# A change to a kernel

A Trainium2 kernel in raw Bass. Each change is traced through the code before it is run; then its result is given, and at the end why.

## The inputs

From the reference program:

~~~python
D_MODEL = 2048
BATCH = 1
SEQ = 512
DEPTH = 1
DEC_BATCH = 8
DEC_SEQ = 8
PAST_LEN = 2048
PAGE_SIZE = 128
HEAD_DIM_A = 64
N_HEADS_A = D_MODEL // 128
N_KV_A = N_HEADS_A // 4
GROUP_A = N_HEADS_A // N_KV_A
WINDOW = 128
ATTN_BLOCK = 128
N_HEADS_R = 8
DK_R = D_MODEL // (4 * N_HEADS_R)
DV_R = 2 * DK_R
RET_CHUNK = 128
PEER_HEADS = 8
N_KEYS = 128
N_EXPERTS = N_KEYS * N_KEYS
PEER_TOPK = 16
D_KEY = 256
D_KEY_HALF = D_KEY // 2
PEER_BLOCK = 128
PLE_DIM = 256
ROPE_THETA = 10000.0
EPS = 1e-6
NEG_INF = -1e30
IN_SIZES = (N_HEADS_A * HEAD_DIM_A, N_KV_A * HEAD_DIM_A, N_KV_A * HEAD_DIM_A,
            N_HEADS_R * DK_R, N_HEADS_R * DK_R, N_HEADS_R * DV_R, N_HEADS_R * DV_R,
            D_MODEL, D_MODEL)
IN_COLS = sum(IN_SIZES)
kernel_name = "hybrid_swa_retention_peer_step"
_drawn_inputs = setup_inputs
def setup_inputs(seed: int = 0) -> dict:
    key = jax.random.key(seed)
    ks = jax.random.split(key, 24)
    f = jnp.float32
    nrm = lambda k, shape, s=1.0: jax.random.normal(k, shape, f) * s
    gain = lambda k, shape: 1.0 + 0.02 * jax.random.normal(k, shape, f)
    return {
        "x_prompt": nrm(ks[0], (BATCH, SEQ, D_MODEL)),
        "x_sample": nrm(ks[1], (DEC_BATCH, DEC_SEQ, D_MODEL)),
        "cache_k_win": nrm(ks[2], (DEPTH, DEC_BATCH, WINDOW, N_KV_A, HEAD_DIM_A)),
        "cache_v_win": nrm(ks[3], (DEPTH, DEC_BATCH, WINDOW, N_KV_A, HEAD_DIM_A)),
        "state_ret": nrm(ks[4], (DEPTH, DEC_BATCH, N_HEADS_R, DK_R, DV_R)),
        "p_prompt": nrm(ks[5], (DEPTH, BATCH, SEQ, PLE_DIM)),
        "p_sample": nrm(ks[6], (DEPTH, DEC_BATCH, DEC_SEQ, PLE_DIM)),
        "ln1": gain(ks[7], (DEPTH, D_MODEL)),
        "w_in": nrm(ks[8], (DEPTH, D_MODEL, IN_COLS), D_MODEL ** -0.5),
        "attn_sinks": nrm(ks[9], (DEPTH, N_HEADS_A), 0.5),
        "ln_ret": gain(ks[10], (DEPTH, N_HEADS_R * DV_R)),
        "w_branch_attn": nrm(ks[11], (DEPTH, N_HEADS_A * HEAD_DIM_A, D_MODEL), (N_HEADS_A * HEAD_DIM_A) ** -0.5),
        "w_branch_ret": nrm(ks[12], (DEPTH, N_HEADS_R * DV_R, D_MODEL), (N_HEADS_R * DV_R) ** -0.5),
        "w_out": nrm(ks[13], (DEPTH, D_MODEL, D_MODEL), D_MODEL ** -0.5),
        "ln2": gain(ks[14], (DEPTH, D_MODEL)),
        "w_peer_query": nrm(ks[15], (DEPTH, D_MODEL, PEER_HEADS * D_KEY), D_MODEL ** -0.5),
        "peer_sub_keys": nrm(ks[16], (DEPTH, 2, N_KEYS, D_KEY_HALF), D_KEY_HALF ** -0.5),
        "peer_u": nrm(ks[17], (DEPTH, N_EXPERTS, D_MODEL), D_MODEL ** -0.5),
        "peer_v": nrm(ks[18], (DEPTH, N_EXPERTS, D_MODEL), PEER_HEADS ** -0.5),
        "ln_ple": gain(ks[19], (DEPTH, D_MODEL)),
        "w_ple_gate": nrm(ks[20], (DEPTH, D_MODEL, D_MODEL), D_MODEL ** -0.5),
        "w_ple_proj": nrm(ks[21], (DEPTH, PLE_DIM, D_MODEL), PLE_DIM ** -0.5),
        "ln_final": gain(ks[22], (D_MODEL,)),
    }
def setup_inputs(seed=0):
    import zlib
    import numpy as np
    out = dict(_drawn_inputs(seed))
    spreads = {}
    factors = {'attn_sinks': 31.979, 'ln_ret': 11.412, 'ln_ple': 200.0, 'ln_final': 22.543, 'ln2': 9.599}
    for name, (base, spread) in spreads.items():
        noise = np.random.default_rng([zlib.crc32(name.encode()), seed]).standard_normal(out[name].shape)
        drawn = base * np.exp(spread * noise) if base else spread * noise
        out[name] = __import__('jax').numpy.asarray(drawn.astype(out[name].dtype))
    for name, factor in factors.items():
        out[name] = (out[name] * factor).astype(out[name].dtype)
    return out
~~~

## The kernel

This version passes the check below. Parts that the changes do not touch are left out, as marked.

~~~python
from contextlib import ExitStack, contextmanager
import numpy as np
import concourse.bass as bass
from concourse import mybir
F32 = mybir.dt.float32
F32R = mybir.dt.float32r
U32 = mybir.dt.uint32
ALU = mybir.AluOpType
ACT = mybir.ActivationFunctionType
AX = mybir.AxisListType
P = 128
D = 2048
KD = D // P
NP_TOK, NB_S, NS_S = 512, 8, 8
T = NP_TOK + NB_S * NS_S
# ... lines 16 to 18 left out
HA, KVA, DA = 16, 4, 64
HR, DKR, DVR = 8, 64, 128
# ... lines 21 to 33 left out
GRP = 4
NG = NCHUNK // GRP
GT = 48
# ... lines 37 to 43 stand in the diff
N_BLOCKS = B_PG + 36
A_IN, A_BR = 0, N_FEAT
A_O = A_BR + 2 * KD
# ... lines 47 to 52 left out
class Chain:
    def __init__(self, eng, sem):
        self.eng, self.sem, self.n, self.loops = eng, sem, 0, []
    def did(self, ins):
        ins.then_inc(self.sem, 1)
        self.n += 1
    def wait(self, back=0):
        v = self.n - back
        for reg, per in self.loops:
            v = reg * per + v
        self.eng.wait_ge(self.sem, v)
# ... lines 64 to 72 left out
def at_step(base, loops, scale=1):
# ... lines 74 to 79 left out
def build(nc, d, o):
    ctx = ExitStack()
    with ctx:
# ... lines 83 to 90 left out
        def run(start, *items):
            out = []
            for name, shape, dt in items:
                out.append(at(name, shape, dt, start))
                size = 4
                for s in shape[1:]:
                    size *= s
                start += (size + 31) // 32 * 32
            return out, start
        TB = T * 4
        (raw, whi, wlo), e = run(0, ("w_raw", [P, 2, 8, P], F32), ("w_hi", [P, 2, 8, P], F32R),
                                 ("w_lo", [P, 2, 8, P], F32R))
        (ones, ident, swap, iota, lns, ln_ret, sink_q, nsink_q, sink_r, nsink_r, sub_k, cdec, rms_m, rstd), e = run(
            e, ("ones", [P, P], F32), ("ident", [P, P], F32), ("swap", [P, P], F32), ("iota", [P, P], F32),
            ("lns", [P, 4, KD], F32), ("ln_ret_c", [P, HR], F32), ("sink_q", [P, 8, 2], F32),
            ("nsink_q", [P, 8, 2], F32), ("sink_r", [P, 1], F32), ("nsink_r", [P, 1], F32),
            ("sub_k", [P, 2, NK], F32), ("cdec", [P, 2, 4], F32), ("rms_m", [P, T], F32), ("rstd", [P, T], F32))
# ... lines 108 to 110 left out
        rM = rA + KD * TB
        rH = rA + 38 * TB
        rZ = rH + 32 * TB
        x = at("x", [P, KD, T], F32, rX)
        h_hi = at("h_hi", [P, KD, T], F32R, rH)
        h_lo = at("h_lo", [P, KD, T], F32R, rH + KD * TB)
        (sq, hf), _ = run(rZ, ("sq", [P, 2, T], F32), ("hf", [P, 4, T], F32))
        feat = at("feat", [P, N_FEAT, T], F32, rA)
        (cos_t, sin_t, spill), e = run(rA + N_FEAT * TB, ("cos_t", [P, T], F32), ("sin_t", [P, T], F32),
                                       ("spill", [P, 2, T], F32))
# ... lines 121 to 131 stand in the diff
        (s0, intra, intra_s, kb), _ = run(
            rA + VR * TB, ("s0", [P, 2, NB_S, P], F32), ("intra", [P, HR, P], F32),
            ("intra_s", [P, HR, 64], F32), ("kb", [P, 2, NB_S, DKR], F32))
        (gn_d, gn_sq, gn_g, gn_ms, gn_rs), _ = run(
            rZ, ("gn_d", [P, 2, T], F32), ("gn_sq", [P, T], F32), ("gn_g", [P, 2, T], F32), ("gn_ms", [P, T], F32),
            ("gn_rs", [P, T], F32))
        gn_var, gn_root = (rms_m, gn_ms), (rstd, gn_rs)
        (oa_hi, oa_lo, or_hi, or_lo), e = run(rA, ("oa_hi", [P, 8, T], F32R), ("oa_lo", [P, 8, T], F32R),
                                              ("or_hi", [P, 8, T], F32R), ("or_lo", [P, 8, T], F32R))
        (g_ab,), _ = run(e, ("g_ab", [P, 2, 2, T], F32))
        (br_t,), _ = run(rZ, ("br_t", [P, 3, T], F32))
        (qf, work, tv, ti, wv, wi, comb, hot, bv, bi, bab, bf, gij, gmx), _ = run(
            rM, ("qf", [P, 2, T], F32), ("work", [P, TT, NK], F32), ("tv", [P, TT, 16, TOPK], F32),
            ("ti", [P, TT, 16, TOPK], F32), ("wv", [P, TT, TOPK], F32), ("wi", [P, TT, TOPK], U32),
            ("comb", [P, PH, 256], F32), ("hot", [P, P, TOPK], F32), ("bv", [P, TT, PH, TOPK], F32), ("bi", [P, P], U32),
            ("bab", [P, 2, P], U32), ("bf", [P, 2, P], F32), ("gij", [P, TT, 3, P], F32),
            ("gmx", [P, TT, PH], F32))
        (gij_t, oh_cur, oh_j, oh_i), _ = run(
            rZ, ("gij_t", [P, T, 3], F32), ("oh_cur", [P, 2, GT, 3], F32), ("oh_j", [P, 2, 4, P], F32),
            ("oh_i", [P, 2, 4, P], F32))
        g_st = at("g_st", [P, 2, NK, GT], F32, rM)
        (a_hi, a_lo, g_in, gl), _ = run(rM, ("a_hi", [P, 2, GRP, T], F32R), ("a_lo", [P, 2, GRP, T], F32R),
                                        ("g_in", [P, 2, NGT, 2, GT], F32), ("gl", [P, 2, T], F32))
        (af,), _ = run(rZ, ("af", [P, 2, T], F32))
        (p_hi, p_lo, proj, sg), _ = run(rM, ("p_hi", [P, 2, T], F32R), ("p_lo", [P, 2, T], F32R),
                                        ("proj", [P, KD, T], F32), ("sg", [P, 2, T], F32))
        p_raw = at("p_raw", [P, 2, T], F32, rZ + 4 * TB)
        PS = ctx.enter_context(nc.psum_tensor("PS", [P, 8, 512], F32))
# ... lines 160 to 163 left out
        names = """raw0 raw1 hi lo used free_a free_b vt const tab x0 x1 x2 x3 x_again kv0 kv1 s0a s0b gn0 gn1 gab0 gab1 gin0 gin1
            p p_done spill0 spill1 gput0 gput1 out win_out kv_out sp_out chain passed passed_pe passed_act
            sq sqm ms rt hf hhi h_done rot rotf rope tr_a tr_k tr_v trf_a trf_k trf_v
# ... lines 167 to 173 stand in the diff
        block = ctx.enter_context(nc.Block())
        @block.sync
        def _(sp):
            def loads(b0, b1):
                with sp.Fori(0, (b1 - b0) // 2) as i:
                    for u in range(2):
                        sp.wait_ge(s_lo, i * 2 + (b0 + u - 1))
# ... lines 181 to 192 left out
            for u in range(2):
                sp.wait_ge(S[f"spill{u}"], 16 * (N_SPILL // 2))
                sp.wait_ge(S[f"gput{u}"], 16 * (NGT // 2))
                sp.wait_ge(S["s0a" if u == 0 else "s0b"], 64)
                sp.wait_ge(S[f"asp{u}"], 16 * (PRE // 2))
        @block.gpsimd
        def _(pool):
# ... lines 200 to 202 left out
            for dst, name in ((ones, "ones"), (ident, "ident"), (swap, "swap"), (iota, "iota"), (lns, "lns"),
                              (ln_ret, "ln_ret"), (sink_q, "sink_q"), (sink_r, "sink_r"), (sub_k, "sub_k"),
                              (cdec, "cdec")):
                pool.dma_start(dst[:], d[name]).then_inc(const, 16)
            pool.dma_start(o["kc"], d["cache_k"][:, NS_S:]).then_inc(out, 16)
            pool.dma_start(o["vc"], d["cache_v"][:, NS_S:]).then_inc(out, 16)
            with pool.Fori(0, N_SPILL // 2) as i:
                for u in range(2):
                    pool.wait_ge(s_free_b, i * 2 + (u + 1))
                    pool.dma_start(d["spill"][i * 2 + u], spill[:, u]).then_inc(S[f"spill{u}"], 16)
            pool.wait_ge(s_used, B_BR)
# ... lines 214 to 222 stand in the diff
            pool.wait_ge(S["tr_v"], TT)
            pool.dma_start(intra[:], d["intra"]).then_inc(tab, 16)
# ... lines 225 to 234 stand in the diff
                pool.wait_ge(S["st_sf"], 2 * t + 2)
                sem = S["s0a" if t % 2 == 0 else "s0b"]
# ... lines 237 to 242 left out
            pool.wait_ge(S["gn_dd"], 1)
            for h in range(HR):
# ... lines 245 to 250 stand in the diff
                for r in range(2):
                    pool.dma_start(g_ab[:, u, r], d["spill"][u + (GA if r == 0 else GB)]).then_inc(S[f"gab{u}"], 16)
            with pool.Fori(1, KD // 2) as i:
                for u in range(2):
                    pool.wait_ge(S["m_done"], i * 2 + (u - 1))
# ... lines 256 to 260 left out
            def split(b, loops=()):
                pool.wait_ge(s_hi, at_step(b + 1, loops))
                nc.gpsimd.tensor_tensor(wlo[:, b % 2], raw[:, b % 2], whi[:, b % 2].bitcast(F32), ALU.subtract
                                        ).then_inc(s_lo, 1)
            def put(t, loops=()):
                bl, tl = [(r, 4) for r in loops], [(r, 2) for r in loops]
                split(B_U + 2 * t + 2, bl)
                split(B_U + 2 * t + 3, bl)
                pool.wait_ge(s_free_b, at_step(N_SPILL + t + 1, tl))
                pool.dma_start(d["asp"][at_step(t, tl)], gsp[:, t % 2]).then_inc(S[f"asp{t % 2}"], 16)
            pool.wait_ge(s_lo, B_U + 2)
            with pool.Fori(0, PRE_A // 2) as i:
                for u in range(2):
                    put(u, [i])
            with pool.Fori(0, NGT // 2) as i:
                for u in range(2):
# ... lines 277 to 298 stand in the diff
                    gates(i * 2 + u, u)
            acts(PRE - 2, 0)
            acts(PRE - 1, 1)
            gates(PRE // 2, 0)
            pool.wait_ge(S["gl"], PRE + 2)
            gates(PRE // 2 + 1, 1)
            with pool.Fori(PRE // 4 + 1, NCHUNK // 4) as i:
                for u in range(2):
                    pool.wait_ge(S["gl"], i * 4 + 2 * u)
                    gates(i * 2 + u, u)
            pool.wait_ge(s_used, B_PG)
            pool.dma_start(p_raw[:], d["pT"]).then_inc(S["p"], 16)
        @block.scalar
        def _(act):
            def split(b, loops=()):
                act.wait_ge(s_raw[b % 2], at_step(16 * (b // 2 + 1), loops, 8))
                if b >= 2:
                    act.wait_ge(s_used, at_step(b - 1, loops))
                nc.scalar.activation(whi[:, b % 2], raw[:, b % 2], ACT.Copy).then_inc(s_hi, 1)
# ... lines 318 to 323 left out
            def roots(r):
                act.wait_ge(S["ms"], r + 1)
                nc.scalar.activation(rstd[:], rms_m[:], ACT.Sqrt).then_inc(S["rt"], 1)
                if r < 3:
                    with act.Fori(0, KD // 4) as i:
                        for u in range(4):
                            act.wait_ge(S["hf"], i * 4 + (KD * r + u + 1))
                            nc.scalar.activation(h_hi[:, i * 4 + u], hf[:, u], ACT.Copy).then_inc(S["hhi"], 1)
# ... lines 332 to 360 left out
            for tt in range(TT):
                n = ROWS[tt]
                act.wait_ge(S["tr_v"], tt + 1)
                nc.scalar.activation(vr_tok[0:n, tt].rearrange("p (a h) v -> p a (h v)", a=2), PS[0:n, 6:8, :],
                                     ACT.Copy).then_inc(S["trf_v"], 1)
            def exps(n):
                act.wait_ge(S["as_m"], n + 1)
                w = 128 if n % 4 == 0 else 256
                for u in range(2):
                    nc.scalar.activation(sm[:, n % 2, u, 0:w], sm[:, n % 2, u, 0:w], ACT.Exp,
                                         bias=mx[:, n % 2, 2 + u:3 + u],
                                         accum_out=sums[:, n % 2, u:u + 1]).then_inc(S["as_e"], 1)
                    nc.scalar.activation(esink[:, n % 2, u:u + 1], sink_q[:, n // 4, u:u + 1], ACT.Exp,
                                         bias=mx[:, n % 2, 2 + u:3 + u]).then_inc(S["as_e"], 1)
            def copy_pt(n):
# ... lines 376 to 379 left out
                nc.scalar.activation(pT[:, n % 2, 0:k], PS[:, 4 + n % 2, 0:128 * k].rearrange(
                    "p (a b) -> p a b", b=P), ACT.Copy).then_inc(S["as_tc"], 1)
# ... lines 382 to 388 left out
            def exps_s(b):
                act.wait_ge(S["bs_m"], b + 1)
                nc.scalar.activation(sm[:, b % 2, 0, 0:192], sm[:, b % 2, 0, 0:192], ACT.Exp,
                                     bias=mx[:, b % 2, 1:2], accum_out=sums[:, b % 2, 0:1]).then_inc(S["bs_e"], 1)
                nc.scalar.activation(esink[:, b % 2, 0:1], sink_r[:], ACT.Exp,
                                     bias=mx[:, b % 2, 1:2]).then_inc(S["bs_e"], 1)
            def copy_pts(b):
                act.wait_ge(S["bs_t"], b + 1)
                if b >= 2:
                    act.wait_ge(S["bs_o"], b - 1)
                else:
                    act.wait_ge(S["as_o"], 32)
                nc.scalar.activation(pT[:, b % 2, 0], PS[:, 4 + b % 2, 0:P], ACT.Copy).then_inc(S["bs_tc"], 1)
# ... lines 402 to 408 left out
            for n in range(16):
                c, t = n // 4, n % 4
                act.wait_ge(S["rt_o"], n + 1)
                nc.scalar.activation(o_r[:, 2 * t:2 * t + 2, c * P:(c + 1) * P], PS[:, 2:4, 0:P],
                                     ACT.Copy).then_inc(S["ro_c"], 1)
            for t in range(4):
                act.wait_ge(S["st_o"], t + 1)
                nc.scalar.activation(o_r[:, 2 * t:2 * t + 2, NP_TOK:T], PS[:, 2:4, 0:64],
                                     ACT.Copy).then_inc(S["ro_c"], 1)
# ... lines 418 to 423 stand in the diff
                if h >= 1:
                    act.wait_ge(S["gn_vv"], h)
                    nc.scalar.activation(gn_root[(h - 1) % 2][:], gn_var[(h - 1) % 2][:], ACT.Sqrt
                                         ).then_inc(S["gn_rt"], 1)
            def weights(b0, n, loops=()):
                with act.Fori(0, n) as j:
# ... lines 430 to 435 left out
            def gelu_out(t, loops=()):
                if t >= 2:
                    act.wait_ge(S[f"asp{t % 2}"], at_step(16 * (t // 2), loops, 16))
# ... lines 439 to 449 left out
            for tt in range(TT):
                act.wait_ge(S["ft_x"], tt + 1)
                nc.scalar.activation(bv[0:ROWS[tt], tt], bv[0:ROWS[tt], tt], ACT.Exp).then_inc(S["ft_e"], 1)
            plain(PRE_A - 2)
            plain(PRE_A - 1)
            act.sem_inc(S["g_ev"], 2)
            def beside(s, loops=()):
                t = PRE_A + s
                bl, ul = [(r, 4) for r in loops], [(r, 24) for r in loops]
                if s >= 2:
                    act.wait_ge(S[f"gput{s % 2}"], at_step(16, [(r, 1) for r in loops], 16))
                for half in range(2):
                    for n in range(6 * half, 6 * half + 6):
                        act.wait_ge(S["g_mm"], at_step(12 * s + n + 3, ul))
                        nc.scalar.activation(g_st[:, s % 2, :, 4 * n:4 * n + 4],
                                             PS[:, n % 2, :].rearrange("p (t i) -> p i t", t=4), ACT.Copy
                                             ).then_inc(S["g_ev"], 1)
# ... lines 467 to 477 left out
            def chunks(b0, t0, loops=()):
                with act.Fori(0, GRP // 2) as j:
                    for u in range(2):
# ... lines 481 to 484 left out
                        act.wait_ge(S["gl"], at_step(t0 + u + 1, tl))
                        nc.scalar.activation(halves(gl[:, u]), ring_b(u), ACT.Gelu).then_inc(s_free_b, 1)
# ... lines 487 to 494 left out
            with act.Fori(0, KD // 2 - 1) as i:
                for u in range(2):
                    split(B_PG + 6 + 2 * u, [(i, 4)])
                    split(B_PG + 7 + 2 * u, [(i, 4)])
                    act.wait_ge(S["pas"], i * 2 + (u + 1))
                    nc.scalar.activation(halves(sg[:, u]), ring_b(u), ACT.Sigmoid).then_inc(s_free_b, 1)
            for n in (KD - 2, KD - 1):
# ... lines 502 to 505 left out
                act.wait_ge(S["pas"], n + 1)
                nc.scalar.activation(halves(sg[:, n % 2]), ring_b(n), ACT.Sigmoid).then_inc(s_free_b, 1)
            act.wait_ge(S["pas"], KD + 2)
            norm(3)
        @block.vector
        def _(dve):
            ch = Chain(dve, S["chain"])
            v = nc.vector
            def split(b, loops=()):
                dve.wait_ge(s_hi, at_step(b + 1, loops))
                v.tensor_tensor(wlo[:, b % 2], raw[:, b % 2], whi[:, b % 2].bitcast(F32), ALU.subtract
                                ).then_inc(s_lo, 1)
            def hi_lo(src, hi, lo):
                ch.did(v.tensor_copy(hi, src))
                ch.wait()
                return v.tensor_tensor(lo, src, hi.bitcast(F32), ALU.subtract)
# ... lines 522 to 534 stand in the diff
                v.tensor_scalar(halves(rms_m[:]), PS[:, 4:6, 0:TH], 1.0 / D, EPS, ALU.mult, ALU.add
                                ).then_inc(S["ms"], 1)
                dve.wait_ge(S["rt"], r + 1)
                inverse_root()
                if split_too:
                    def scaled(k, u):
                        v.scalar_tensor_tensor(hf[:, u], x[:, k], lns[:, r, bass.ds(k, 1)], rstd[:], ALU.mult, ALU.mult
# ... lines 542 to 559 left out
                else:
                    with dve.Fori(0, KD // 2) as i:
                        for u in range(2):
                            v.scalar_tensor_tensor(x[:, i * 2 + u], x[:, i * 2 + u], lns[:, r, bass.ds(i * 2 + u, 1)],
                                                   rstd[:], ALU.mult, ALU.mult).then_inc(S["h_done"], 1)
# ... lines 565 to 581 left out
            for r, f in enumerate(ROPE):
# ... lines 583 to 585 left out
                v.scalar_tensor_tensor(halves(rot_s[:]), PS[:, 2 * (r % 2):2 * (r % 2) + 2, 0:TH], s,
                                       halves(sin_t[:]), ALU.mult, ALU.mult).then_inc(S["rotf"], 1)
                ch.wait()
                dve.wait_ge(S["rotf"], r + 1)
                v.tensor_tensor(feat[:, f], rot_c[:], rot_s[:], ALU.add).then_inc(S["rope"], 1)
                dve.wait_ge(S["rope"], r + 1)
            for tt in range(TT):
                n = ROWS[tt]
                dve.wait_ge(S["tr_a"], tt + 1)
                v.tensor_copy(v_tok[0:n, tt], PS[0:n, 4, 0:256]).then_inc(S["trf_a"], 1)
                dve.wait_ge(S["tr_k"], tt + 1)
                src = PS[0:n, 5, :].rearrange("p (h k) -> p h k", h=HR)
                if tt < 4:
                    v.tensor_tensor(k_tok[0:n, tt], src, kdec[0:n, :].unsqueeze(2).broadcast_to([n, HR, DKR]),
                                    ALU.mult).then_inc(S["trf_k"], 1)
                else:
                    v.tensor_copy(k_tok[0:n, tt], src).then_inc(S["trf_k"], 1)
            def a_mask(n):
# ... lines 604 to 611 left out
                ch.wait()
                ch.did(v.tensor_reduce(mx[:, q, 0:2], sm[:, q, :, 0:w], AX.X, ALU.max, negate=True))
                ch.wait()
                v.tensor_tensor(mx[:, q, 2:4], mx[:, q, 0:2], nsink_q[:, n // 4], ALU.min).then_inc(S["as_m"], 1)
            def a_prob(n):
# ... lines 617 to 620 left out
                ch.wait()
                ch.did(v.reciprocal(den[:, q, 2:4], den[:, q, 0:2]))
                ch.wait()
                v.tensor_tensor(sm[:, q, :, 0:w], sm[:, q, :, 0:w], den[:, q, 2:4].unsqueeze(2).broadcast_to([P, 2, w]),
                                ALU.mult).then_inc(S["as_p"], 1)
            def a_out(n):
                dve.wait_ge(S["as_o"], n + 1)
                v.tensor_copy(o_a[:, n // 4, (n % 4) * P:(n % 4 + 1) * P], PS[:, 6 + n % 2, 0:P]
                              ).then_inc(S["as_of"], 1)
            for p in range(2):
                ch.did(v.tensor_copy(qs[:, :, p].rearrange("p b (g s) -> p g b s", g=4),
# ... lines 632 to 644 stand in the diff
                if b >= 2:
                    dve.wait_ge(S["bs_t"], b - 1)
                else:
                    dve.wait_ge(S["as_t"], 32)
                for kv in range(KVA):
                    r = slice(32 * kv, 32 * kv + 32)
                    bank = 2 * q + kv % 2
                    ch.did(v.scalar_tensor_tensor(sm[r, q, 0, 0:128], PS[r, bank, 0:128], SCALE, mask_c[r, :],
                                                  ALU.mult, ALU.add))
                    ch.did(v.scalar_tensor_tensor(sm[r, q, 0, 128:192], PS[r, bank, 128:192], SCALE,
                                                  mask_n[r, b], ALU.mult, ALU.add))
                ch.wait()
                ch.did(v.tensor_reduce(mx[:, q, 0:1], sm[:, q, 0, 0:192], AX.X, ALU.max, negate=True))
                ch.wait()
                v.tensor_tensor(mx[:, q, 1:2], mx[:, q, 0:1], nsink_r[:], ALU.min).then_inc(S["bs_m"], 1)
            def b_prob(b):
                q = b % 2
                dve.wait_ge(S["bs_e"], 2 * b + 2)
                ch.did(v.tensor_tensor(den[:, q, 0:1], sums[:, q, 0:1], esink[:, q, 0:1], ALU.add))
                ch.wait()
                ch.did(v.reciprocal(den[:, q, 1:2], den[:, q, 0:1]))
                ch.wait()
                v.tensor_scalar(sm[:, q, 0, 0:192], sm[:, q, 0, 0:192], den[:, q, 1:2], None, ALU.mult
                                ).then_inc(S["bs_p"], 1)
            def b_out(b):
# ... lines 670 to 682 stand in the diff
                cols = slice(c * P, (c + 1) * P)
                if n >= 2:
                    dve.wait_ge(S["rt_o"], n - 1)
                v.tensor_tensor(qx[:, n % 2], feat[:, QR + t, cols], cross[:, t, 0:P], ALU.mult
                                ).then_inc(S["rt_qx"], 1)
                dve.wait_ge(S["rt_mm"], n + 1)
                v.tensor_tensor(att[:, n % 2], PS[:, 0:2, 0:P], intra[:, 2 * t:2 * t + 2], ALU.mult
# ... lines 690 to 693 left out
                else:
                    dve.wait_ge(S["rt_sf"], n - 3)
                    v.scalar_tensor_tensor(s_prompt[:, t], s_prompt[:, t], cdec[:, 0, t:t + 1], PS[:, 6, 0:P],
                                           ALU.mult, ALU.add).then_inc(S["rt_sf"], 1)
                    dve.wait_ge(S["ro_c"], n + 1)
                    dst = o_r[:, 2 * t:2 * t + 2, cols]
                    v.tensor_tensor(dst, dst, PS[:, 4:6, 0:P], ALU.add).then_inc(S["rt_of"], 1)
            for t in range(4):
# ... lines 702 to 708 left out
                v.tensor_tensor(att[0:64, t % 2, :, 0:64], PS[0:64, 0:2, 0:64], intra_s[0:64, 2 * t:2 * t + 2],
                                ALU.mult).then_inc(S["st_at"], 1)
# ... lines 711 to 718 left out
                dst = o_r[:, 2 * t:2 * t + 2, NP_TOK:T]
                v.tensor_tensor(dst, dst, PS[:, 4:6, 0:64], ALU.add).then_inc(S["st_of"], 1)
                dve.wait_ge(S["s0a" if t % 2 == 0 else "s0b"], 16 * (1 + 2 * (t // 2)))
                for q in range(2):
                    dve.wait_ge(S["st_s"], 2 * t + q + 1)
                    st = s0[:, t % 2, 4 * q:4 * q + 4]
                    v.scalar_tensor_tensor(st, st, cdec[:, 1, t:t + 1],
                                           PS[:, 6 + q, :].rearrange("p (b v) -> p b v", b=4),
                                           ALU.mult, ALU.add).then_inc(S["st_sf"], 1)
# ... lines 728 to 733 left out
            def centred(h):
                dve.wait_ge(S["gn_mu"], h + 1)
                b = 4 * (h % 2)
                v.scalar_tensor_tensor(halves(gn_d[:, h % 2]), PS[:, b:b + 2, 0:TH], -1.0 / DVR, halves(o_r[:, h]),
                                       ALU.mult, ALU.add).then_inc(S["gn_dd"], 1)
            def variance(h):
                dve.wait_ge(S["gn_v"], h + 1)
                b = 4 * (h % 2) + 2
                v.tensor_scalar(halves(gn_var[h % 2][:]), PS[:, b:b + 2, 0:TH], 1.0 / DVR, EPS, ALU.mult, ALU.add
                                ).then_inc(S["gn_vv"], 1)
# ... lines 744 to 750 stand in the diff
                    variance(h + 1)
                dve.wait_ge(S["gn_rt"], h + 1)
                inverse_root(gn_root[h % 2], gn_var[h % 2])
                ch.did(v.scalar_tensor_tensor(gn_d[:, h % 2], gn_d[:, h % 2], ln_ret[:, h:h + 1], gn_root[h % 2][:],
                                              ALU.mult, ALU.mult))
                ch.wait()
                dve.wait_ge(S[f"gn{h % 2}"], 16 * (h // 2 + 1))
                ch.did(v.tensor_tensor(gn_d[:, h % 2], gn_d[:, h % 2], gn_g[:, h % 2], ALU.mult))
                ch.wait()
                hi_lo(gn_d[:, h % 2], or_hi[:, h], or_lo[:, h]).then_inc(S["gn_done"], 1)
# ... lines 761 to 763 left out
            with ch.loop(KD // 2, 4) as i:
                for u in range(2):
# ... lines 766 to 773 left out
                    ch.wait()
                    hi_lo(br_t[:, 2], h_hi[:, i * 2 + u], h_lo[:, i * 2 + u]).then_inc(S["m_done"], 1)
                    dve.wait_ge(S["m_done"], i * 2 + (u + 1))
            dve.wait_ge(S["x_again"], 16)
            with dve.Fori(0, KD // 2) as i:
                for u in range(2):
# ... lines 780 to 782 left out
                    v.tensor_tensor(xt, xt, ring_a(u), ALU.add).then_inc(s_free_a, 1)
            dve.wait_ge(s_free_a, A_Q)
            norm(1, True)
            def query(t, loops=()):
# ... lines 787 to 789 left out
                if t or loops:
                    dve.wait_ge(S["sc_mm"], at_step(t, [(r, 2) for r in loops]))
                v.tensor_copy(halves(qf[:, t % 2]), ring_a(t)).then_inc(s_free_a, 1)
            def settled():
                ch.wait()
                dve.sem_inc(S["passed"], 1)
            def top16(t, loops=()):
                dve.wait_ge(S["sc_mm"], at_step(t + 2, [(r, 2) for r in loops]))
                ch.did(v.tensor_copy(work[:, 0:4], PS[:, 6, :].rearrange("p (t n) -> p t n", t=4)))
                ch.did(v.tensor_copy(work[0:64, 4], PS[0:64, 7, 0:NK]))
                ch.wait()
                dve.sem_inc(S["sc_f"], 1)
# ... lines 802 to 818 left out
            dve.sem_inc(S["sc_f"], 1)
# ... lines 820 to 875 left out
            for tt, n in enumerate(ROWS):
                v.tensor_tensor(gij[0:n, tt, 0].rearrange("p (h k) -> p h k", h=PH), bv[0:n, tt],
                                gmx[0:n, tt].unsqueeze(2).broadcast_to([n, PH, TOPK]), ALU.mult
                                ).then_inc(S["ft_g"], 1)
            for tt, n in enumerate(ROWS):
                dve.wait_ge(S["tr_g"], tt + 1)
                v.tensor_copy(gij_t[:, tt * P:tt * P + n], PS[:, tt % 4, 0:384].rearrange("p (c t) -> p t c", c=3)[:, 0:n]
                              ).then_inc(S["trf_g"], 1)
            dve.wait_ge(S["trf_g"], TT)
            with ch.loop(NGT // 2, 2 * (1 + 12 * 7)) as i:
                for u in range(2):
                    ch.wait()
                    ch.did(v.tensor_copy(oh_cur[:, u], gij_t[:, bass.ds(i * (2 * GT) + GT * u, GT)]))
                    ch.wait()
                    for n in range(12):
                        dve.wait_ge(S["g_mm"], i * 24 + (12 * u + n + 1))
                        for k in range(4):
# ... lines 893 to 898 left out
                            else:
                                last.then_inc(S["oh"], 1)
            dve.wait_ge(S["oh"], T // 4)
            def gated(par, c, g0, loops):
# ... lines 903 to 906 left out
                v.tensor_tensor(af[:, c % 2].rearrange("p (a b) -> p a b", a=NGT),
                                gl[:, c % 2].rearrange("p (a b) -> p a b", a=NGT), g_in[:, c // 2, :, c % 2],
                                ALU.mult).then_inc(S["gl"], 1)
                dve.wait_ge(S["gl"], at_step(t + 3, tl))
                hi_lo(af[:, c % 2], a_hi[:, par, c], a_lo[:, par, c]).then_inc(S["a_rdy"], 1)
                dve.wait_ge(S["a_rdy"], at_step(t + 1, tl))
            def from_dram(par, c, g0, loops=()):
                dve.wait_ge(S[f"gl{c % 2}"], at_step(16 * (2 * g0 + c // 2 + 1), loops, 32))
                gated(par, c, g0, loops)
# ... lines 916 to 923 left out
            def values_beside(g, loops=()):
# ... lines 925 to 927 left out
                for j in range(4):
                    for s in range(2):
                        dve.wait_ge(S["vt"], at_step(8 * g + 2 * j + s + 1, bl))
                        xt = halves(x[:, 4 * j + 2 * s])
                        v.tensor_tensor(xt, xt, ring_a(0), ALU.add).then_inc(s_free_a, 1)
                        dve.wait_ge(s_used, at_step(B_V + 8 * g + 2 * j + s + 1, bl))
# ... lines 934 to 940 stand in the diff
                dve.wait_ge(s_free_a, at_step(A_V + KD * g0, tl))
                dve.sem_inc(S["passed"], 1)
                with dve.Fori(0, 4) as j:
                    for s in range(2):
                        dve.wait_ge(S["vt"], at_step(8 * g0 + s + 1, [*vl, (j, 2)]))
                        xt = halves(x[:, j * 4 + 2 * s])
                        v.tensor_tensor(xt, xt, ring_a(0), ALU.add).then_inc(s_free_a, 1)
                        dve.wait_ge(s_used, at_step(b0 + s + 1, [*bl, (j, 2)]))
                        xt = halves(x[:, j * 4 + (2 * s + 1)])
# ... lines 950 to 958 stand in the diff
            values_beside(NPRE - 2)
            with ch.loop((NG - NPRE) // 2, 2 * GRP) as i:
# ... lines 961 to 966 left out
            for k in range(2):
                hi_lo(p_raw[:, k], p_hi[:, k], p_lo[:, k]).then_inc(S["p_done"], 1)
# ... lines 969 to 978 left out
            dve.sem_inc(S["pas"], 2)
            def ple(t, loops=(), more=True):
# ... lines 981 to 987 left out
                ch.wait()
                v.tensor_tensor(x[:, n], x[:, n], proj[:, n], ALU.add).then_inc(S["pas"], 1)
# ... lines 990 to 994 left out
            dve.wait_ge(S["pas"], KD + 2)
            norm(3, False)
        @block.tensor
        def _(pe):
            mm = nc.tensor.matmul
# ... lines 1000 to 1010 left out
            def full_tile(dst, b, xh, xl, loops=(), h0=None):
                for s in range(2):
                    pe.wait_ge(s_lo, at_step(b + s + 1, loops))
# ... lines 1014 to 1073 left out
            def a_scores(n):
                t, c = n // 4, n % 4
                if n >= 2:
                    pe.wait_ge(S["as_m"], n - 1)
                k0 = max(c - 1, 0) * P
                w = (c + 1) * P - k0
                for u in range(2):
                    r = slice(64 * u, 64 * u + 64)
                    ins = mm(PS[:, 2 * (n % 2) + u, 0:w], feat[r, QA + t, c * P:(c + 1) * P],
                             feat[r, KA + t // 4, k0:(c + 1) * P], start=True, stop=True)
                ins.then_inc(S["as_mm"], 1)
# ... lines 1085 to 1098 left out
            def a_values(n):
# ... lines 1100 to 1106 left out
                for u in range(2):
                    kv = 2 * (t // 4) + u
                    for k in range(nb):
                        ins = mm(PS[64 * u:64 * u + 64, 6 + n % 2, 0:P],
# ... lines 1111 to 1125 stand in the diff
                    pe.wait_ge(S["as_m"], 32)
                for kv in range(KVA):
                    p, u = kv // 2, kv % 2
                    r = slice(64 * u, 64 * u + 64)
# ... lines 1130 to 1136 stand in the diff
                pe.wait_ge(S["bs_p"], b + 1)
                if b >= 2:
                    pe.wait_ge(S["bs_tc"], 2 * b - 2)
                else:
                    pe.wait_ge(S["as_tc"], 32)
                pe.transpose(PS[:, 4 + b % 2, 0:P], sm[:, b % 2, 0, 0:P], ident[:])
                pe.transpose(PS[0:64, 4 + b % 2, P:2 * P], sm[:, b % 2, 0, P:P + 64], ident[:]
                             ).then_inc(S["bs_t"], 1)
            def b_values(b):
# ... lines 1146 to 1150 left out
                for kv in range(KVA):
                    p, u = kv // 2, kv % 2
# ... lines 1153 to 1168 stand in the diff
            for n in range(16):
                c, t = n // 4, n % 4
# ... lines 1171 to 1173 left out
                for u in range(2):
                    r = slice(64 * u, 64 * u + 64)
                    ins = mm(PS[:, u, 0:P], feat[r, KR + t, cols], feat[r, QR + t, cols], start=True, stop=True)
# ... lines 1177 to 1279 left out
            pe.sem_inc(S["sc_mm"], 1)
# ... lines 1281 to 1305 left out
            pe.sem_inc(S["g_mm"], 2)
# ... lines 1307 to 1412 left out
def kernel(**inputs):
# ... lines 1414 to 1436 left out
    arrays = dict(
# ... lines 1438 to 1442 left out
        ckT=g["cache_k_win"][0].reshape(NB_S, P, 2, 2, DA).transpose(3, 4, 0, 2, 1).reshape(P, NB_S, 2, P),
# ... lines 1444 to 1456 left out
    d["asp"] = nc.dram_tensor("act_scr", (PRE, P, T), F32, kind="Internal").ap()
# ... lines 1458 to 1471 left out
~~~

## The check

Each version is built for the chip and then run in the instruction-level simulator with its race detector on. The run must end, and the outputs must be finite and agree with the reference within bounds. A version can fail by a data race, a semaphore race, a deadlock, NaN or inf, wrong values, a read of memory that it has not written, or a refusal by the build. The simulator fills memory that was never written with NaN and refuses most reads of bytes that still belong to an earlier tile.

## Change 1, to the kernel above

~~~diff
--- before.py
+++ after.py
@@ -37,7 +37,7 @@
 NGT = T // GT
 NPRE = 8
 PRE = NPRE * GRP
-PRE_A, PRE_B = PRE - NGT - 6, PRE - 6
+PRE_A, PRE_B = PRE - NGT - 4, PRE - 4
 B_V = B_U + PRE * 2
 B_UV = B_V + (NPRE - 1) * 8
 B_PG = B_U + 2 * NCHUNK * 2
@@ -121,11 +121,13 @@
         (pT, att, s_prompt, qx, rot_c, rot_s, qs), _ = run(
             rA + (N_FEAT + 2) * TB, ("pT", [P, 2, 4, P], F32), ("att", [P, 2, 2, P], F32),
             ("s_prompt", [P, 4, P], F32), ("qx", [P, 2, P], F32), ("rot_c", [P, T], F32), ("rot_s", [P, T], F32), ("qs", [P, NB_S, 2, 4 * NS_S], F32))
-        (v_tok, k_tok, vr_tok, o_a, o_r), _ = run(
+        (v_tok, k_tok, vr_tok, o_a, o_r), e = run(
             rH, ("v_tok", [P, TT, 256], F32), ("k_tok", [P, TT, HR, DKR], F32), ("vr_tok", [P, TT, HR, DVR], F32),
             ("o_a", [P, 8, T], F32), ("o_r", [P, HR, T], F32))
-        (ck, cv, mask_p, mask_c, mask_n, cross, kdec, mkd, sm, mx, sums, esink, den), _ = run(
-            rZ, ("ck", [P, 2, 2, P], F32), ("cv", [P, 2, 256], F32), ("mask_p", [P, 256], F32),
+        (ck, cv), _ = run(e - HR * TB, ("ck", [P, NB_S, 2, P], F32),
+                          ("cv", [P, NB_S, 256], F32))
+        (mask_p, mask_c, mask_n, cross, kdec, mkd, sm, mx, sums, esink, den), _ = run(
+            rZ, ("mask_p", [P, 256], F32),
             ("mask_c", [P, P], F32), ("mask_n", [P, NB_S, 64], F32), ("cross", [P, 4, 192], F32),
             ("kdec", [P, HR], F32), ("mkd", [P, HR, NB_S], F32), ("sm", [P, 2, 2, 256], F32),
             ("mx", [P, 2, 4], F32), ("sums", [P, 2, 2], F32), ("esink", [P, 2, 2], F32), ("den", [P, 2, 4], F32))
@@ -167,7 +169,7 @@
             as_mm as_m as_e as_p as_t as_tc as_o as_of bs_mm bs_m bs_e bs_p bs_t bs_tc bs_o bs_of
             rt_mm rt_at rt_qx rt_o rt_of rt_s rt_sf ro_c st_mm st_at st_kb st_o st_of st_s st_sf
             gn_mu gn_dd gn_q gn_v gn_vv gn_rt gn_done
-            oab m_done sc_mm sc_f ft_x ft_e ft_g tr_g trf_g oh g_mm g_ev gl a_rdy pas asp0 asp1 gl0 gl1""".split()
+            oah oab m_done sc_mm sc_f ft_x ft_e ft_g tr_g trf_g oh g_mm g_ev gl a_rdy pas asp0 asp1 gl0 gl1""".split()
         S = {n: ctx.enter_context(nc.semaphore("s_" + n)) for n in names}
         s_raw = [S["raw0"], S["raw1"]]
         s_hi, s_lo, s_used, s_free_a, s_free_b = S["hi"], S["lo"], S["used"], S["free_a"], S["free_b"]
@@ -214,9 +216,8 @@
             for dst, name in ((cos_t, "cos"), (sin_t, "sin"), (mask_p, "mask_p"), (mask_c, "mask_c"),
                               (mask_n, "mask_n"), (cross, "cross"), (kdec, "kdec"), (mkd, "mkd")):
                 pool.dma_start(dst[:], d[name]).then_inc(tab, 16)
-            for b in range(2):
-                pool.dma_start(ck[:, b], d["ckT"][:, b]).then_inc(S[f"kv{b}"], 16)
-                pool.dma_start(cv[:, b], d["cache_v"][b]).then_inc(S[f"kv{b}"], 16)
+            pool.dma_start(ck[:], d["ckT"]).then_inc(S["kv0"], 16)
+            pool.dma_start(cv[:], d["cache_v"].rearrange("b p c -> p b c")).then_inc(S["kv1"], 16)
             pool.wait_ge(S["rope"], 10)
             pool.dma_start(o["k_new"], feat[:, KA:KA + 2, 384:T]).then_inc(S["kv_out"], 16)
             pool.dma_start(o["v_new"], feat[:, VA:VA + 2, 384:T]).then_inc(S["kv_out"], 16)
@@ -225,10 +226,6 @@
             pool.dma_start(intra_s[:], d["intra_s"]).then_inc(tab, 16)
             for t in range(2):
                 pool.dma_start(s0[:, t], d["state"][:, t]).then_inc(S["s0a" if t == 0 else "s0b"], 16)
-            for b in range(2, NB_S):
-                pool.wait_ge(S["bs_o"], b - 1)
-                pool.dma_start(ck[:, b % 2], d["ckT"][:, b]).then_inc(S[f"kv{b % 2}"], 16)
-                pool.dma_start(cv[:, b % 2], d["cache_v"][b]).then_inc(S[f"kv{b % 2}"], 16)
             pool.wait_ge(S["rt_sf"], 16)
             pool.dma_start(o["s_pr"], s_prompt[:]).then_inc(S["sp_out"], 16)
             for t in range(4):
@@ -245,6 +242,9 @@
                 if h >= 2:
                     pool.wait_ge(S["gn_done"], h - 1)
                 pool.dma_start(gn_g[:, h % 2], d["spill"][GR + h]).then_inc(S[f"gn{h % 2}"], 16)
+                pool.wait_ge(S["oah"], h + 1)
+                nc.gpsimd.tensor_tensor(oa_lo[:, h], o_a[:, h], oa_hi[:, h].bitcast(F32), ALU.subtract
+                                        ).then_inc(S["oab"], 1)
             pool.wait_ge(S["oab"], 8)
             pool.wait_ge(S["sp_out"], 16)
             for u in range(2):
@@ -277,22 +277,31 @@
                     put(PRE_A + u, [i])
                     pool.wait_ge(S["g_ev"], i * 24 + (12 * u + 14))
                     pool.dma_start(d["g_scr"][i * 2 + u], g_st[:, u]).then_inc(S[f"gput{u}"], 16)
-            with pool.Fori(0, (PRE - PRE_B) // 2) as i:
-                for u in range(2):
-                    put(PRE_B + u, [i])
-            for u in range(2):
-                pool.wait_ge(S[f"gput{u}"], 16 * (NGT // 2))
-                pool.wait_ge(S[f"asp{u}"], 16 * (PRE // 2))
             def gates(q, u):
                 pool.dma_start(g_in[:, u], d["g_scr"][:, :, bass.ds(q * 2, 2)].rearrange("b j i t -> j b i t")
                                ).then_inc(S[f"gin{u}"], 16)
             def acts(t, u):
                 pool.wait_ge(S["gl"], t + 1)
                 pool.dma_start(gl[:, u], d["asp"][t]).then_inc(S[f"gl{u}"], 16)
+            put(PRE_B)
+            put(PRE_B + 1)
+            for u in range(2):
+                pool.wait_ge(S[f"gput{u}"], 16 * (NGT // 2))
+                pool.wait_ge(S[f"asp{u}"], 16 * (PRE_B // 2))
             for u in range(2):
                 acts(u, u)
                 gates(u, u)
-            with pool.Fori(1, PRE // 4) as i:
+            acts(2, 0)
+            acts(3, 1)
+            gates(2, 0)
+            put(PRE_B + 2)
+            put(PRE_B + 3)
+            for u in range(2):
+                pool.wait_ge(S[f"asp{u}"], 16 * (PRE // 2))
+            acts(4, 0)
+            acts(5, 1)
+            gates(3, 1)
+            with pool.Fori(2, PRE // 4) as i:
                 for u in range(2):
                     acts(i * 4 + (2 * u - 2), 0)
                     acts(i * 4 + (2 * u - 1), 1)
@@ -418,6 +427,7 @@
             for h in range(HR + 1):
                 if h < HR:
                     act.wait_ge(S["gn_dd"], h + 1)
+                    nc.scalar.activation(oa_hi[:, h], o_a[:, h], ACT.Copy).then_inc(S["oah"], 1)
                     if h >= 1:
                         act.wait_ge(S["gn_v"], h)
                     nc.scalar.activation(gn_sq[:], gn_d[:, h % 2], ACT.Square).then_inc(S["gn_q"], 1)
@@ -522,13 +532,11 @@
             def inverse_root(rstd=rstd, rms_m=rms_m):
                 ch.did(v.reciprocal(rstd[:], rstd[:]))
                 ch.wait()
+                ch.did(v.scalar_tensor_tensor(rms_m[:], rms_m[:], -0.5, rstd[:], ALU.mult, ALU.mult))
+                ch.wait()
                 ch.did(v.tensor_tensor(rms_m[:], rms_m[:], rstd[:], ALU.mult))
                 ch.wait()
-                ch.did(v.tensor_tensor(rms_m[:], rms_m[:], rstd[:], ALU.mult))
-                ch.wait()
-                ch.did(v.tensor_scalar(rms_m[:], rms_m[:], -0.5, 1.5, ALU.mult, ALU.add))
-                ch.wait()
-                ch.did(v.tensor_tensor(rstd[:], rstd[:], rms_m[:], ALU.mult))
+                ch.did(v.scalar_tensor_tensor(rstd[:], rms_m[:], 1.5, rstd[:], ALU.add, ALU.mult))
                 ch.wait()
             def norm(r, split_too):
                 dve.wait_ge(S["sqm"], KD * (r + 1) + 2)
@@ -632,13 +640,13 @@
                                      feat[:, QA + 4 * p:QA + 4 * p + 4, NP_TOK:T].rearrange(
                                          "p g (b s) -> p g b s", b=NB_S)))
             dve.wait_ge(S["as_e"], 2)
-            for n in range(32 + 2):
+            for n in range(32 + 3):
                 if n < 32:
                     a_mask(n)
                 if 1 <= n < 33:
                     a_prob(n - 1)
-                if n >= 2:
-                    a_out(n - 2)
+                if n >= 3:
+                    a_out(n - 3)
             def b_mask(b):
                 q = b % 2
                 dve.wait_ge(S["bs_mm"], b + 1)
@@ -670,13 +678,13 @@
                 dve.wait_ge(S["bs_o"], b + 1)
                 v.tensor_copy(o_a[:, :, NP_TOK + 8 * b:NP_TOK + 8 * b + 8],
                               PS[:, 6 + b % 2, 0:64].rearrange("p (g s) -> p g s", s=8)).then_inc(S["bs_of"], 1)
-            for b in range(NB_S + 2):
+            for b in range(NB_S + 3):
                 if b < NB_S:
                     b_mask(b)
                 if 1 <= b < NB_S + 1:
                     b_prob(b - 1)
-                if b >= 2:
-                    b_out(b - 2)
+                if b >= 3:
+                    b_out(b - 3)
             dve.wait_ge(S["tab"], 16 * 10)
             for n in range(16):
                 c, t = n // 4, n % 4
@@ -744,7 +752,6 @@
             centred(0)
             centred(1)
             for h in range(HR):
-                hi_lo(o_a[:, h], oa_hi[:, h], oa_lo[:, h]).then_inc(S["oab"], 1)
                 if h == 0:
                     variance(0)
                 if h + 1 < HR:
@@ -934,7 +941,8 @@
                         xt = halves(x[:, 4 * j + 2 * s + 1])
                         v.tensor_tensor(xt, xt, ring_a(1), ALU.add).then_inc(s_free_a, 1)
                         split(B_V + 8 * g + 2 * j + s + 2, bl)
-                    from_dram((g + 1) % 2, j, g + 1, loops)
+                        if s == 0:
+                            from_dram((g + 1) % 2, j, g + 1, loops)
             def values(b0, g0, loops=()):
                 bl, tl = [(r, 16 * n) for r, n in loops], [(r, KD * n) for r, n in loops]
                 vl = [(r, 8 * n) for r, n in loops]
@@ -950,9 +958,9 @@
                         v.tensor_tensor(xt, xt, ring_a(1), ALU.add).then_inc(s_free_a, 1)
                         split(b0 + s + 2, [*bl, (j, 2)])
             dve.sem_inc(S["gl"], 2)
-            dve.wait_ge(s_lo, B_V + 2)
             for c in range(GRP):
                 from_dram(0, c, 0)
+            dve.wait_ge(s_lo, B_V + 2)
             with ch.loop((NPRE - 1) // 2, 2 * GRP) as i:
                 for g in range(2):
                     values_beside(g, [(i, 2)])
@@ -1111,15 +1119,15 @@
                                  v_tok[:, c - nb + 1 + k, kv * DA:(kv + 1) * DA], pT[:, n % 2, u * nb + k],
                                  start=k == 0, stop=k == nb - 1)
                 ins.then_inc(S["as_o"], 1)
+            a_scores(0)
             for n in range(32 + 2):
-                if n < 32:
-                    a_scores(n)
+                if n + 1 < 32:
+                    a_scores(n + 1)
                 if 1 <= n < 33:
                     a_turn(n - 1)
                 if n >= 2:
                     a_values(n - 2)
             def b_scores(b):
-                pe.wait_ge(S[f"kv{b % 2}"], 32 * (b // 2 + 1))
                 if b >= 2:
                     pe.wait_ge(S["bs_m"], b - 1)
                 else:
@@ -1130,7 +1138,7 @@
                     q = qs[r, b, p]
                     rows = slice(32 * kv, 32 * kv + 32)
                     bank = 2 * (b % 2) + u
-                    mm(PS[rows, bank, 0:P], q, ck[r, b % 2, p], start=True, stop=True)
+                    mm(PS[rows, bank, 0:P], q, ck[r, b, p], start=True, stop=True)
                     ins = mm(PS[rows, bank, P:P + 64], q, feat[r, KA + p, NP_TOK:T], start=True, stop=True)
                 ins.then_inc(S["bs_mm"], 1)
             def b_turn(b):
@@ -1153,16 +1161,19 @@
                     dst = PS[64 * u:64 * u + 64, 6 + b % 2, 32 * p:32 * p + 32]
                     c = slice(kv * DA, (kv + 1) * DA)
                     r = slice(32 * kv, 32 * kv + 32)
-                    mm(dst, cv[:, b % 2, c], pT[:, b % 2, 0, r], start=True, stop=False)
+                    mm(dst, cv[:, b, c], pT[:, b % 2, 0, r], start=True, stop=False)
                     ins = mm(dst, v_tok[0:64, 4, c], pT[0:64, b % 2, 1, r], start=False, stop=True)
                 ins.then_inc(S["bs_o"], 1)
+            for u in range(2):
+                pe.wait_ge(S[f"kv{u}"], 16)
+            b_scores(0)
             for b in range(NB_S + 2):
+                if b + 1 < NB_S:
+                    b_scores(b + 1)
+                if 1 <= b < NB_S + 1:
+                    b_turn(b - 1)
                 if b >= 2:
                     b_values(b - 2)
-                if b < NB_S:
-                    b_scores(b)
-                if 1 <= b < NB_S + 1:
-                    b_turn(b - 1)
             pe.wait_ge(S["bs_m"], NB_S)
             pe.wait_ge(S["bs_tc"], 2 * NB_S)
             pe.wait_ge(S["bs_of"], NB_S)
~~~

### Trace

1. Hunks in order.
   - `PRE_A, PRE_B` become 16 and 28 (were 14 and 26; `PRE`=32, `NGT`=12).
   - `ck`, `cv` hold all 8 batches and lie at `e - HR*TB`, on `o_r`; `mask_p` to `den` move down to `rZ`.
   - New semaphore `oah`.
   - Pool: one DMA each on `kv0` and `kv1`; the reload loop with its `bs_o` waits is gone.
   - Pool computes `oa_lo` and increments `oab`.
   - Pool: the last four `put`s are interleaved with the first `acts` and `gates`.
   - ACT writes `oa_hi` and increments `oah`.
   - `inverse_root` has four operations instead of five.
   - DVE: `a_out` and `b_out` lag by 3; `hi_lo` of `o_a` is removed.
   - DVE: `from_dram` comes after s==0, and before the wait for `s_lo`.
   - PE: scores run one trip ahead; the `kv` waits move before the loop; `ck`, `cv` are indexed by `b`; b order is scores, turn, values.

2. Space for `ck`, `cv`. TB=2304, so `o_r` is 18432 bytes. `ck` is 8·2·128·4=8192, `cv` 8·256·4=8192, together 16384, so both fit. In rH, `v_tok` 5120, `k_tok` 10240, `vr_tok` 20480 and `o_a` 18432 put `o_r` at 54272 to 72704, under 32·TB=73728 of the h area. The DMA overwrites h while projections might read it? `pool.wait_ge(s_used, B_BR)` stands ahead of it, after the projection blocks. Neither neighbour is touched.

3. When is `o_r` first written? ACT's copy waits `rt_o`≥1. PE raises that after all b matmuls and after its wait `bs_of`≥NB_S; `b_out(7)` follows `bs_o`≥8. All reads of `ck`, `cv` have completed by then. PE reads only after `kv0`≥16 and `kv1`≥16, one DMA per semaphore. Sources: `ckT` is (P,8,2,P), and `cache_v` rearranged is (p,8,256), matching the destinations. The removed `bs_o` waits protected slot reuse that no longer exists; pool next waits `rt_sf`, and `s0` was issued before the removed block.

4. New rZ layout: `mask_p` 0–1024, `mask_c` –1536, `mask_n` –3584, `cross` –6656, `kdec` –6688, `mkd` –6944, `sm` –11040, `den` ends 11168. `gn_d` is 0–4608, `gn_sq` –6912, `gn_g` –11520. Can a gn write meet a live mask or `cross`? `gn_d` is written by DVE after `gn_mu`, i.e. after PE consumed outputs that derive from `qx` made with `cross`. ACT's `gn_sq` waits `gn_dd`, and pool's `gn_g` waits `gn_dd`≥1. `sm` was last read in the b phase, before `bs_of` 8. No overlap is live.

5. a phase. PE trip n: scores(n+1) needs `as_m`≥n, i.e. mask(n-1). Trip 0: scores(1), no wait; trip 1: scores(2) needs mask(0), turn(0) needs prob(0). DVE trip 1: mask(1), whose scores exist, then prob(0). Trip 10: scores(11) needs mask(9), which needs scores(9); turn(9) needs prob(9) in DVE trip 10, behind mask(10) (scores from PE trip 9) and out(7), values(7) from PE trip 9. values(8) reuses bank 6 and needs out(6), DVE trip 9. No cycle. Banks: scores(11) writes 2,3, last read by mask(9). Last trips: `range(35)` reaches out(31). The waits in `a_mask` and `a_values` are partly left out; they stay tied to their own index.

6. b phase. PE: scores(0), then trip b: scores(b+1) (mask(b-1)), turn(b-1), values(b-2). Trip 5: scores(6) needs `bs_m`≥5, mask(4); turn(4) needs prob(4), DVE trip 5 behind mask(5), which needs `bs_t`≥4, turn(3), PE trip 4. Does `b_out` lag block values? values(3) needs out(1), DVE trip 4. `copy_pts(4)` needs `bs_o`≥3, values(2), PE trip 4. Turn before values asks for `bs_tc`≥6, copies through batch 2. There is no cycle: followed back, each need of PE ends at an earlier PE trip. `range(11)` reaches b_out(7).

7. `inverse_root`: (m·-0.5)·r, then ·r, then (·+1.5)·r gives r(1.5-0.5mr²), the same Newton step. Each result is chained and waited on; it is called outside `ch.loop`, and `ch.wait` uses the running count, so four instead of five stays consistent.

8. The oa split. ACT after `gn_dd`≥h+1 reads `o_a[:,h]`; its writers in DVE precede, through `bs_of`, PE, `gn_mu` and `gn_dd`. It writes rA 0–8·TB; attention and retention reads of feat ended before `gn_mu`. Pool waits `oah`≥h+1, then writes `oa_lo`. Could `oa_lo` overwrite k, v still going out on `kv_out`? The wait must stand in DVE's left-out lines before `centred(0)`, or earlier on pool; lines not shown. The old DVE writer had no printed wait after `centred(0)` either, and `gn_dd` carries anything before it. Operands match the existing pool `split`: fp32 SBUF, f32r output, no PSUM.

9. Cycle through pool? DVE h needs `gn{h%2}` DMA h; pool reaches it after `oah`≥h, i.e. `gn_dd`≥h, centred(h-1). For h=1: `gn_dd`≥1 comes at once. `gn_done`≥h-1 is unchanged. `oab` still reaches 8, all from pool, and PE's left-out wait on it now implies both halves. The removed DVE `hi_lo` carried a `ch.wait()`; variance(h+1) overwrites `gn_var` read in trip h-1, whose reads were already waited on in `inverse_root`. `gn_d[h]` is ordered by `gn_dd`→ACT→`gn_rt`.

10. Pool tail. The middle loop covers 16..27, then put(28), put(29). The wait `asp0`≥16·14=224 comes after DMA 15 is issued: can DMA 15's partial counts meet it while DMA 14 is in flight? The Trainium skill's DMA page warns of exactly this sharing. But ACT's `gelu_out(28)` waits `asp0`≥16·(28//2)=224 before its `free_b`, and put(28) waits that `free_b`. DMA 14 is complete before DMA 15 starts. The same holds for 29. Records 0–27 are in DRAM, and acts 0..3 need only those.

11. `gl` starts at 2: acts(0), acts(1) pass; acts(2) needs 3, acts(3) needs 4, so gates(2,0) overwrites `g_in[0]` after tiles 0,1. put(30), put(31) follow; put(31) splits B_U+64=B_V and B_V+1. Then asp≥256, acts(4), acts(5), gates(3,1) after `gl`≥6; the loop from i=2 begins at acts(6). Each index is issued once.

12. Does pool now wait on a DVE that waits on pool? DVE passes `oh`≥144 with g tiles finished at 27, then `from_dram` needs only acts 0..3 and gates 0,1; its `s_lo` wait now comes after them. Had it stayed before, acts(2) would block on put(31). The move is what makes the order live. `a_hi`, `a_lo`, `g_in`, `gl` (50688 bytes from rM) overlay `g_st` (49152), released by the `gput` waits before acts(0). `af` at rZ covers `gij_t`, dead after the loop. Is `gsp`, still in use for tiles 30,31, near? Its address is left out; it already coexisted with `g_st` at rM and with the rZ 16256 bytes, so it overlaps at most the last 1536 bytes below rH. A two-T buffer does not fit there without h.

13. `values_beside`: `from_dram` after s==0 overwrites the other parity. At j=0 the wait `s_used`≥B_V+8g+1 shows PE inside group g, so matmuls of g-1 are complete (matmuls complete in order). Four calls per group keep 2·GRP.

14. The left-out loops take the new `PRE_A`, `PRE_B`; both stay even and 12 apart. No fault was found. Riskiest is the reordered pool tail, closed by `gelu_out`'s `asp` wait and by the moved `s_lo` wait. The residue is unseen lines around `kv_out` and `PRE_A`. The forecast is a pass.

Verdict before the run: it passes the check (chance of passing: 80 in 100).

### Result

The version passed the check.

## Why change 1 passed

A near version deadlocked:

~~~text
DeadlockException: Deadlock detected!
simulate(): machine quiescent with 40 timeline(s) still parked — deadlock:
  core 0 I-10309: parked on SemWait { wait: SyncWait { sync_type: semaphore, id: 103, ant_name: Some("s_lo"), wait_mode: sem_ge_reg, wait_value: None, wait_reg: Some("PE_tmp_10306") }, receive_overhead_ns: 29 }
  core 
~~~

From that version to this one:

~~~diff
--- before.py
+++ after.py
@@ -959,7 +959,7 @@
                         split(b0 + s + 2, [*bl, (j, 2)])
             dve.sem_inc(S["gl"], 2)
-            dve.wait_ge(s_lo, B_V + 2)
             for c in range(GRP):
                 from_dram(0, c, 0)
+            dve.wait_ge(s_lo, B_V + 2)
             with ch.loop((NPRE - 1) // 2, 2 * GRP) as i:
                 for g in range(2):
~~~

The place most easily broken is the new Pool tail. `acts(2, 0)` and `acts(3, 1)` now stand ahead of `put(PRE_B + 2)` and `put(PRE_B + 3)`. They wait `gl`≥3 and `gl`≥4. DVE's `dve.sem_inc(S["gl"], 2)` supplies only 2; the rest comes from `gated`. `put(31)` performs the splits of blocks B_U+64 = B_V and B_V+1, so `s_lo` reaches B_V+2 only after it.

In this version `from_dram(0, c, 0)` runs before `dve.wait_ge(s_lo, B_V + 2)`. It needs `acts` 0..3 and `gates` 0, 1. The first two `acts` pass on `gl`=2, and tiles 0 and 1 raise it to 3 and 4, which releases the others. Pool then reaches both `put`s.

The near version has the wait first. DVE waits for `put(31)`, and Pool waits at `acts(2, 0)` for `gl`≥3, which only DVE can raise. By count `s_lo` stops at B_U+62, after `put(29)`. The message prints only a PE timeline parked on `s_lo` with a register value, likely the read of block B_U+62, a victim of the cycle. The DVE and Pool pair comes from the code. The order is in the code: each queue runs in order, DVE's increment of `gl` stands behind its wait for `s_lo`, and Pool's increments of `s_lo` in `put(31)` stand behind its wait for `gl`.

On a chip. No chip run of this version is shown, and a pass in the simulator leaves that open.

The trace in hindsight. The forecast was right, and step 12 decided it by naming the moved `s_lo` wait as what keeps the order live. Its wording "acts(2) would block on put(31)" is false: `acts(2, 0)` is ahead of `put(PRE_B + 3)` on Pool and would block on `gl`≥3; DVE would block on `put(31)`.

Step 5 says prob(9) is "behind mask(10) … and out(7)". In DVE trip 10 `a_prob(9)` precedes `a_out(7)`; the last out before it is out(6). The conclusion stands.

The space sums, `gl`, `asp` and trip counts recount correctly. Step 8 (`kv_out`), step 9 (PE's `oab` wait), step 12 (place of `gsp`) and step 14 (uses of `PRE_A`) rested on left-out lines. The pass settles them for the simulator only.

To carry over. When loads that wait on a consumer's progress are moved ahead of other work on an in-order queue, check that the consumer makes that progress before it waits for anything the displaced work signals.
